# A change to a kernel

A Trainium2 kernel in raw Bass. Each change is traced through the code before it is run; then its result is given, and at the end why.

## The inputs

From the reference program:

~~~python
D_MODEL = 1024
BATCH = 1
SEQ = 1024
DEPTH = 1
DEC_BATCH = 8
DEC_SEQ = 8
PAST_LEN = 4096
PAGE_SIZE = 128
MLA_HEADS = 8
NOPE_DIM = 64
ROPE_DIM = 32
V_DIM = 64
Q_LORA = 384
KV_LORA = 256
MLA_WIDTH = MLA_HEADS * V_DIM
MLA_SCALE = (NOPE_DIM + ROPE_DIM) ** -0.5
ROPE_THETA = 10000.0
Q_BLOCK = 128
CONV_DIM = D_MODEL // 2
CONV_WIDTH = 3
MEM_LEN = 256
X_HEADS = 4
X_HEAD_DIM = 128
X_WIDTH = X_HEADS * X_HEAD_DIM
X_SCALE = X_HEAD_DIM ** -0.5
N_BRANCH = 3
NORM_EPS = 1e-6
DEEPNORM_ALPHA = (2 * DEPTH) ** 0.25
DEEPNORM_BETA = (8 * DEPTH) ** -0.25
NEG_INF = -1e30
SPLIT_SIZES = (Q_LORA, KV_LORA, ROPE_DIM, MLA_WIDTH,
               CONV_DIM, CONV_DIM, CONV_DIM, CONV_DIM,
               X_WIDTH, X_WIDTH, N_BRANCH * D_MODEL)
IN_COLS = int(sum(SPLIT_SIZES))
SPLIT_POINTS = tuple(int(v) for v in np.cumsum(SPLIT_SIZES)[:-1])
kernel_name = "hybrid_mla_shortconv_memxattn_step"
~~~

The reference program's inputs, by name, type and shape:

~~~text
x_prompt: float32 [1, 1024, 1024]
x_sample: float32 [8, 8, 1024]
mem_prompt: float32 [1, 256, 1024]
cache_ckv: float32 [1, 320, 128, 256]
cache_kr: float32 [1, 320, 128, 32]
cache_conv: float32 [1, 8, 2, 512]
cache_mem_k: float32 [1, 8, 256, 4, 128]
cache_mem_v: float32 [1, 8, 256, 4, 128]
page_table: int32 [8, 32]
w_in: float32 [1, 1024, 7328]
q_norm_g: float32 [1, 384]
kv_norm_g: float32 [1, 256]
w_uq: float32 [1, 384, 768]
w_uk: float32 [1, 256, 8, 64]
w_uv: float32 [1, 256, 8, 64]
conv_w: float32 [1, 3, 512]
w_mk: float32 [1, 1024, 512]
w_mv: float32 [1, 1024, 512]
w_p_mla: float32 [1, 512, 1024]
w_p_conv: float32 [1, 512, 1024]
w_p_x: float32 [1, 512, 1024]
w_o: float32 [1, 1024, 1024]
ln_g: float32 [1, 1024]
ln_b: float32 [1, 1024]
~~~

## The kernel

This version passes the check below. Parts that the changes do not touch are left out, as marked.

~~~python
from contextlib import ExitStack
import numpy as np
import concourse.bass as bass
from concourse import mybir
F32 = mybir.dt.float32
F32R = mybir.dt.float32r
I32 = mybir.dt.int32
ALU = mybir.AluOpType
ACT = mybir.ActivationFunctionType
AX = mybir.AxisListType.X
P = 128
BANK = 512
# ... lines 13 to 15 left out
SEQ, DECB, DECS, MEM = 1024, 8, 8, 256
CONV_W = 3
NS = DECB * DECS
T = SEQ + NS
NPT = SEQ // P
NT = NPT + 1
PAST, PAGE = 4096, 128
# ... lines 23 to 28 left out
MLAW, CONVD, XH, XD = H * VD, D // 2, 4, 128
# ... lines 30 to 51 left out
def rows(i):
    return P if i < NPT else NS
# ... lines 54 to 57 left out
        self.nc, self.at = nc, at
# ... lines 59 to 65 left out
def project_latents(nc, ps, a, k, at):
# ... lines 67 to 86 left out
    assert w_at + 4 * (2 * QT * H * QK + 4 * CT * H * VD) <= w_at + 8 * KT * LAT
# ... lines 88 to 104 left out
    assert k["qkv_at"] + 3 * size <= w_at + 8 * KT * LAT and k["w_end"] + size <= k["top"] - 4 * 3 * P
# ... lines 106 to 111 left out
    with ExitStack() as c:
# ... lines 113 to 128 left out
        block = c.enter_context(nc.Block())
        @block.sync
        def _(sp):
# ... lines 132 to 155 left out
            def x_dma(i):
                if i >= 2:
                    sp.wait_ge(turned, i - 1)
                src = a["x_prompt"][0, i * P:(i + 1) * P] if i < NPT else a["x_sample"].rearrange("b s d -> (b s) d")
# ... lines 160 to 324 left out
        def _(dve):
# ... lines 326 to 337 left out
            def make(n):
# ... lines 339 to 343 left out
                elif n < 4:
# ... lines 345 to 403 left out
            for tt, r in ((slice(0, NPT), P), (slice(NPT, NT), NS)):
# ... lines 405 to 409 left out
            dve.tensor_tensor(kr[:, 0:NPT], krt[:, 0:NPT], krs[:, 0:NPT], ALU.add)
            dve.tensor_tensor(kr[0:NS, NPT], krt[0:NS, NPT], krs[0:NS, NPT], ALU.add)
            make(NGR // 2 + 6)
            dve.wait_ge(normed, NT)
            dve.tensor_copy(k["cn"][:, :], tok[0:NS, NPT, QL:QL + KVL])
# ... lines 415 to 445 left out
def make_qkv(nc, ps, a, k, at, block):
    uqh, uql, kvh, kvl, kr, tok = k["uqh"], k["uql"], k["kvh"], k["kvl"], k["kr"], k["tok"]
    assert at <= k["qkv_at"] - 4 * (2 * QT * H * QK + 4 * CT * H * VD)
# ... lines 449 to 452 left out
    assert m.at <= k["high"]
# ... lines 454 to 460 left out
    assert m.at <= k["top"] - 4 * 3 * P
    order = [NPT] + list(range(NPT))
    LAST = NPT
    with ExitStack() as c:
# ... lines 465 to 483 left out
        def _(sp):
            sp.dma_start(a["new_ckv_p"][0, 0].rearrange("(t p) c -> p t c", p=P),
                         tok[:, 0:NPT, QL:QL + KVL]).then_inc(out, 16)
            sp.dma_start(a["new_ckv_s"][0].rearrange("b s c -> (b s) c"),
                         tok[0:NS, NPT, QL:QL + KVL]).then_inc(out, 16)
            sp.dma_start(a["new_kr_p"][0, 0].rearrange("(t p) c -> p t c", p=P), kr[:, 0:NPT, :]).then_inc(out, 16)
            sp.dma_start(a["new_kr_s"][0].rearrange("b s c -> (b s) c"), kr[0:NS, NPT, :]).then_inc(out, 16)
            sp.wait_ge(out, 64)
        @block.tensor
        def _(pe):
            def turn(p):
# ... lines 495 to 503 left out
                if i == NPT:
# ... lines 505 to 561 left out
        def _(act):
            def hi(p):
# ... lines 564 to 571 left out
                if i < NPT:
# ... lines 573 to 577 left out
            def keep_q(p):
# ... lines 579 to 581 left out
                for half in range(2):
                    cols = slice(half * 4 * QK, (half + 1) * 4 * QK)
                    last = nc.scalar.activation(k["q"][:, i, cols] if i < NPT else k["q_s"][:, cols],
# ... lines 585 to 618 left out
        def _(dve):
# ... lines 620 to 631 left out
            def rope(p):
# ... lines 633 to 637 left out
                qr = (k["q"][:, i, :] if i < NPT else k["q_s"][:, :]).rearrange("p (h n) -> p h n", n=QK)[:, :, NOPE:QK]
# ... lines 639 to 668 left out
def prompt_attention(nc, ps, a, k, at, block):
    m = Map(nc, k["y_at"])
    k["w_mk"] = m("p4_w_mk", [P, KT, XW])
    k["mem"] = Map(nc, k["top"])("p4_mem", [P, MEM // P, D])
    m = Map(nc, at)
    qh, ql, kh, kl = k["split"]
    PR, PT, LAG = 8, 4, 3
    QB = 2 * P
    pr = m("p3_pr", [P, PR, SEQ])
    pt = m("p3_pt", [P, PT, BANK])
    low = m("p3_low", [VD, 2, QB])
    nmax, tot, rec = m("p3_nmax", [P, PR]), m("p3_tot", [P, PR]), m("p3_rec", [P, PR])
    assert m.at <= k["split_at"]
    blocks = [(h, j) for h in range(H) for j in BLOCKS]
    NB = len(blocks)
# ... lines 684 to 689 stand in the diff
    PAIRS = [[((0, 0), (0, 1)), ((0, 2), (0, 3))], [((1, 0), (2, 0))], [((2, 1), (2, 2))], [((3, 0), (3, 1))]]
    def pairs(g):
        if not 0 <= g < NB:
            return []
        return [[("chunk", g - g % 4 + b, m) for b, m in pair] for pair in PAIRS[g % 4]]
    def chunks(g):
        return [item for pair in pairs(g) for item in pair]
    by_pe = lambda g: [item for item in turns(g) if item[2] < 2]
    ring = []
    for g in range(NB + LAG):
        ring += chunks(g - LAG)[:2] + by_pe(g) + chunks(g - LAG)[2:]
    place = {r: p for p, r in enumerate(ring)}
    chunk_no = {r: c for c, r in enumerate([r for r in ring if r[0] == "chunk"])}
# ... lines 703 to 707 left out
        both = [(2 * m, 0), (2 * m, 1), (2 * m + 1, 0), (2 * m + 1, 1)]
        return both if m < j else [both[0], both[1], both[3]]
    with ExitStack() as c:
# ... lines 711 to 713 left out
        scored, masked, maxed, exped, recd, normed = (sem("scored"), sem("masked"), sem("maxed"), sem("exped"),
# ... lines 715 to 718 left out
        def wait_out(eng, item):
            if item[0] == "turn":
                eng.wait_ge(lo_done, turn_no[item] + 1)
            else:
                eng.wait_ge((pt_act, pt_dve)[chunk_no[item] % 2], chunk_no[item] // 2 + 1)
# ... lines 724 to 741 left out
        def _(pe):
# ... lines 743 to 748 left out
                    i = (part % 2) * 4 + j
                    src = k["q"][:, i, n * QK:(n + 1) * QK]
                    last = pe.transpose(ps[0:QK, 4 + p % 2, j * P:(j + 1) * P], src, k["ident"][:, :])
                last.then_inc(turned, 1)
            def turn_probs(item):
                _, g, m = item
                p = place[item]
                wait_out(pe, ring[p - 2])
                if m == 0:
                    pe.wait_ge(normed, 2 * g + 2)
                for x, (kt, e) in enumerate(members(item)):
                    last = pe.transpose(ps[:, 4 + p % 2, x * P:(x + 1) * P],
                                        pr[:, (2 * g + e) % PR, kt * P:(kt + 1) * P], k["ident"][:, :])
# ... lines 762 to 774 stand in the diff
                q = slice(i * P, (i + 1) * P)
                for ck in range(i // 4 + 1):
                    k0, kn = ck * BANK, min(BANK, (i + 1) * P - ck * BANK)
                    for j, (x, w) in enumerate(((qh, kh), (qh, kl), (ql, kh))):
                        last = pe.matmul(ps[:, b + ck, 0:kn], x[:, s, q], w[:, s, k0:k0 + kn],
                                         start=(j == 0), stop=(j == 2))
                last.then_inc(scored, 1)
            def values(item):
                _, g, m = item
                h, j = blocks[g]
                c = chunk_no[item]
                wait_out(pe, item)
                if c == 0:
                    pe.wait_ge(k_kept, H)
                    pe.wait_ge(v_kept, NPT)
# ... lines 790 to 798 left out
            for g in range(NB + LAG):
# ... lines 800 to 805 left out
                if g == 0:
                    pe.wait_ge(k_kept, 6)
                    keys_product(pe, ps, k, 6)
                    pe.wait_ge(v_kept, NPT)
# ... lines 810 to 824 left out
        def _(act):
            def high(item):
                if item[2] < 2:
                    act.wait_ge(turned, place[item] + 1)
                else:
                    act.wait_ge(k_kept, H // 2 + item[1] // 2 + 1)
                if item[1] >= 2:
                    act.wait_ge(scored, (item[1] - 1) * NPT)
                src, hi, _ = turn_ends(item)
                nc.scalar.activation(hi, src, ACT.Copy).then_inc(hi_done, 1)
            def keep(item):
                c = chunk_no[item]
                act.wait_ge(turned, place[item] + 1)
                if c >= PT:
                    act.wait_ge(valued, c - PT + 1)
# ... lines 840 to 846 stand in the diff
                    act.wait_ge(recd, n - PR + 1)
                src = ps[:, b:b + n_chunks(n), :].rearrange("p b w -> p (b w)")
                nc.scalar.activation(pr[:, n % PR, 0:w], src[:, 0:w], ACT.Exp, bias=nmax[:, n % PR:n % PR + 1],
                                     accum_out=tot[:, n % PR:n % PR + 1]).then_inc(exped, 1)
            def keep_low(g):
                q0 = 0 if blocks[g][1] else P
                act.wait_ge(valued, chunk_no[("chunk", g, blocks[g][1])] + 1)
                if g >= 2:
                    act.wait_ge(y_done, g - 1)
                nc.scalar.activation(low[:, g % 2, q0:QB], ps[VD:2 * VD, 6 + g % 2, q0:QB], ACT.Copy).then_inc(low_done, 1)
            for g in range(NB + LAG + 1):
                mine = [item for item in chunks(g - LAG) if chunk_no[item] % 2 == 0]
                if 1 <= g <= NB:
                    exp(2 * g - 1)
# ... lines 861 to 863 left out
                for item in mine[:1]:
                    keep(item)
# ... lines 866 to 869 left out
                for item in mine[1:]:
                    keep(item)
                if g > LAG:
                    keep_low(g - LAG - 1)
        @block.vector
        def _(dve):
            def lower(item):
                dve.wait_ge(hi_done, turn_no[item] + 1)
                src, hi, lo = turn_ends(item)
                dve.tensor_tensor(lo, src, f32(hi), ALU.subtract).then_inc(lo_done, 1)
            def keep(item):
                c = chunk_no[item]
                dve.wait_ge(turned, place[item] + 1)
                if c >= PT:
                    dve.wait_ge(valued, c - PT + 1)
# ... lines 885 to 891 stand in the diff
                src = ps[:, b:b + n_chunks(n), :].rearrange("p b w -> p (b w)")
                dve.tensor_tensor(src[:, w - P:w], src[:, w - P:w], k["causal"][:, :], ALU.add).then_inc(masked, 1)
                dve.wait_ge(masked, n + 1)
                dve.tensor_reduce(nmax[:, n % PR:n % PR + 1], src[:, 0:w], AX, ALU.max, negate=True).then_inc(maxed, 1)
            def recip(n):
                dve.wait_ge(exped, n + 1)
                if n >= PR:
                    dve.wait_ge(normed, n - PR + 1)
                dve.reciprocal(rec[:, n % PR:n % PR + 1], tot[:, n % PR:n % PR + 1]).then_inc(recd, 1)
            def join(g):
                h, j = blocks[g]
                q0 = 0 if j else P
                out = k["y_mla"][(h % 2) * VD:(h % 2 + 1) * VD, h // 2, j * QB:(j + 1) * QB]
                if g == 0:
# ... lines 906 to 911 left out
            for g in range(NB + LAG + 1):
# ... lines 913 to 917 left out
                for item in mine[:1]:
                    keep(item)
# ... lines 920 to 925 left out
                for item in mine[1:]:
                    keep(item)
# ... lines 928 to 930 left out
        def _(pool):
            for n in range(NU):
                w = (units[n][1] + 1) * P
# ... lines 934 to 938 left out
S, LAG, AHEAD, NSC, IN_FLIGHT = 4, G, 6, G + 4, 4
# ... lines 940 to 942 left out
def decode_space(nc, k, at):
# ... lines 944 to 952 left out
    assert m.at <= e["end"]
# ... lines 954 to 997 left out
def cross_prompt(nc, ps, a, k, at, e, clear_old):
# ... lines 999 to 1009 left out
    assert m.at <= k["dec_at"]
# ... lines 1011 to 1013 left out
    assert m.at <= TOP - 4 * 2 * CT * H * VD
    KV_BANK, LAT_BANK, KT_BANK = ((7, 4), (5, 6)), (1, 2), (0, 3)
    units = [(4 * b + i, h) for b in range(NPT // 4) for h in range(XH) for i in range(4)]
    NU = len(units)
    k["y_x_rest"] = (*units[NU - 4], 5 + (NU // 4 - 1) % 2)
    with ExitStack() as c:
# ... lines 1020 to 1029 left out
        scored, maxed, exped, recd = sem("scored"), sem("maxed"), sem("exped"), sem("recd")
        normed, p_turned, pt_done = sem("normed"), sem("p_turned"), sem("pt_done")
        o_done, y_kept, q_stored = sem("o_done"), sem("y_kept"), sem("q_stored")
        block = c.enter_context(nc.Block())
# ... lines 1034 to 1056 left out
        def _(pe):
# ... lines 1058 to 1104 left out
            def scores(n):
                i, h = units[n]
                if n >= 3:
                    pe.wait_ge(exped, n - 2)
# ... lines 1109 to 1119 left out
            def values(f):
                _, h = units[4 * f]
# ... lines 1122 to 1124 left out
                if f >= 2:
                    pe.wait_ge(y_kept, f - 1)
# ... lines 1127 to 1129 left out
                last.then_inc(o_done, 1)
            for n in range(NU + 6):
                if n < NU:
                    scores(n)
                if 3 <= n < NU + 3:
# ... lines 1135 to 1138 left out
        def _(act):
# ... lines 1140 to 1157 left out
            def exp(n):
# ... lines 1159 to 1162 left out
                nc.scalar.activation(pr[:, n % PR, :], ps[:, n % 3, 0:MEM], ACT.Exp, bias=nmax[:, n % PR:n % PR + 1],
                                     accum_out=tot[:, n % PR:n % PR + 1]).then_inc(exped, 1)
            def keep_probs(pair):
                f = pair // 2
                act.wait_ge(p_turned, 2 * pair + 2)
                if f >= 2:
                    act.wait_ge(o_done, f - 1)
# ... lines 1170 to 1172 left out
            def keep_y(f):
                i, h = units[4 * f]
                act.wait_ge(o_done, f + 1)
                nc.scalar.activation(k["y_x"][:, h, i * P:i * P + BANK], ps[:, 5 + f % 2, :], ACT.Copy).then_inc(y_kept, 1)
            for n in range(NU + 6):
                if n < NU:
                    exp(n)
                if n >= 4 and n % 2 == 0 and n - 4 < NU:
                    keep_probs((n - 4) // 2)
                if n >= 11 and n % 4 == 3 and n // 4 - 2 < NU // 4 - 1:
                    keep_y(n // 4 - 2)
        @block.vector
        def _(dve):
# ... lines 1186 to 1230 left out
            for n in range(NU + 1):
                if n < NU:
                    dve.wait_ge(scored, n + 1)
                    if n >= PR:
                        dve.wait_ge(exped, n - PR + 1)
                    dve.tensor_reduce(nmax[:, n % PR:n % PR + 1], ps[:, n % 3, 0:MEM], AX, ALU.max,
                                      negate=True).then_inc(maxed, 1)
                if n:
                    q = (n - 1) % PR
                    dve.wait_ge(exped, n)
# ... lines 1241 to 1282 left out
def late_space(nc, k, e, at, dec_at):
# ... lines 1284 to 1286 left out
    assert m.at <= k["dec_at"]
    m = Map(nc, at)
    late["q"] = m("p6_q", [P, DECB, XH, P // XH])
    assert m.at <= at + 4 * (2 * NT * ROPE + CT * NS + NS + KVL) == dec_at
# ... lines 1291 to 1300 left out
    def x_free(blk, part):
        lo = x_at + X_AT[blk, part] * X_BLOCK
        size = 4 * ROWK * KVL
        assert e["raw_r_end"] <= lo and lo + X_BLOCK <= e["end"] + NAT * size
# ... lines 1305 to 1309 left out
def decode_attention(nc, ps, a, k, at, e, late, clear_old):
# ... lines 1311 to 1334 left out
    assert m.at <= k["kv_at"]
    with ExitStack() as c:
# ... lines 1337 to 1339 left out
        upper, shifted, low_max, maxed, exped = (sem("upper"), sem("shifted"), sem("low_max"), sem("maxed"),
                                                 sem("exped"))
# ... lines 1342 to 1348 left out
        block = c.enter_context(nc.Block())
# ... lines 1350 to 1374 left out
        def _(pe):
            def turn_side(j):
# ... lines 1377 to 1380 left out
                pe.wait_ge(exped, j * (G + 1) + 1)
# ... lines 1382 to 1384 left out
                if 0 < j < DECB - 1:
                    last = turn_out(j - 1)
                last.then_inc(side_turned, 1)
            def turn_out(b):
                pe.wait_ge(o_normed, b + 1)
                for t in range(CT):
                    last = pe.matmul(ps[:, SIDE, (1 + t) * R:(2 + t) * R], on[:, t * P:(t + 1) * P], pair_id[:, :],
                                     start=True, stop=True)
                return last
# ... lines 1394 to 1428 left out
            def turn_probs(p):
                pe.wait_ge(exped, p // G * (G + 1) + 3 + p % G)
# ... lines 1431 to 1455 left out
            for n in range(0, NG, S):
# ... lines 1457 to 1464 left out
                elif p > 0 and p % G == 0:
# ... lines 1466 to 1479 left out
            for p in range(NG - G, NG, 2):
# ... lines 1481 to 1483 left out
                if p == NG - G:
                    pe.wait_ge(side_kept, DECB)
                    turn_out(DECB - 2).then_inc(o_turned, 1)
            pe.wait_ge(o_placed, 1)
            turn_out(DECB - 1).then_inc(o_turned, 1)
# ... lines 1489 to 1498 left out
        def _(act):
# ... lines 1500 to 1513 left out
            def exps(b, g):
# ... lines 1515 to 1519 left out
                nc.scalar.activation(x, x, ACT.Exp, bias=nmax[0:r, b % 2:b % 2 + 1],
                                     accum_out=tots[0:r, b % 2, g + 1:g + 2]).then_inc(exped, 1)
# ... lines 1522 to 1547 left out
        def _(dve):
# ... lines 1549 to 1567 left out
            def keep_scores(n):
# ... lines 1569 to 1576 left out
                if g == G - 1:
# ... lines 1578 to 1591 left out
                    elif b >= 2:
                        dve.wait_ge(exped, (b - 1) * (G + 1))
# ... lines 1594 to 1601 left out
            def total(b):
                s = b % 2
                one = lambda x, lo, hi: x[lo:hi, s:s + 1]
                dve.wait_ge(exped, (b + 1) * (G + 1))
# ... lines 1606 to 1685 left out
NGRP, NPROD, NW, RAW, RST = 24, 7, 3, 3, 7
X_OF = (B11, T1, T2, B21, T3, B22, T4)
A11, S1, S2, A12, S3, S4, A22 = range(NPROD)
# ... lines 1689 to 1692 left out
def merge_space(nc, k, at, late):
# ... lines 1694 to 1710 left out
    assert m.at <= late["x_at"]
# ... lines 1712 to 1727 left out
def w_source(e, q):
# ... lines 1729 to 1735 left out
    return {A11: raw_half(e, 2 * g, 0), A12: raw_half(e, 2 * g + 1, 0), A22: raw_half(e, 2 * g + 1, 1)}[i]
def wait_raw(eng, e, n):
    eng.wait_ge(e["w_got"][n % RAW], 16 * (n // RAW + 1))
def wait_source(eng, e, q):
    if q >= NQ1:
        wait_raw(eng, e, RU1 + (q - NQ1) // 2)
        return
    g, i = divmod(q, NPROD)
    if i in (A11, A12, A22):
        wait_raw(eng, e, 2 * g + (i != A11))
    else:
        eng.wait_ge(e["s_done"], 4 * g + (S1, S2, S3, S4).index(i) + 1)
# ... lines 1748 to 1754 left out
def w_sum(dve, e, g, i):
# ... lines 1756 to 1763 left out
    elif i == S2:
# ... lines 1765 to 1768 left out
    elif i == S3:
        dve.wait_ge(e["w_lo"], NPROD * g + S1 + 1)
        dve.wait_ge(e["s_done"], 4 * g + 2)
        op = dve.tensor_tensor(first[:, :, :], raw_half(e, n, 0), raw_half(e, n, 1), ALU.subtract)
    else:
        dve.wait_ge(e["w_lo"], NPROD * g + S2 + 1)
        op = dve.tensor_tensor(second[:, :, :], raw_half(e, n + 1, 0), second[:, :, :], ALU.subtract)
    op.then_inc(e["s_done"], 1)
def wait_raw_free(sp, e, n):
    if n < RAW:
        return
    old = n - RAW
    if old < RU1:
        g = old // 2
        sp.wait_ge(e["s_done"], 4 * g + 3 + old % 2)
# ... lines 1784 to 1790 stand in the diff
    cc, ccT, cw = Map(nc, cc_at)("p6_cc", [2 * DECB, CONVD]), e["ccT"], e["cw"]
    groups = merge_groups()
    MT = MEM // P
    R = P // XH
    kv_late = m("p6_kv", [P, DECB - FIRST, 2, MT, XW])
    kT = m("p6_kT", [P, 2, XH, MEM])
    q = e["q"]
    pr = m("p6_pr", [P, 2, MEM])
    assert m.at <= e["cw_end"] - 4 * (4 * 2 * DECB + 16) and e["cw_end"] <= k["kv_at"] < e["x_at"] < cc_at
    m = Map(nc, k["small_at"])
    pt = m("p6_pt", [P, 2, MT, P])
    o = m("p6_o", [P, 2, XD])
    nmax, tot, rec = m("p6_nmax", [P, 2]), m("p6_tot", [P, 2]), m("p6_rec", [P, 2])
    assert m.at <= k["y_at"]
    def kv(b):
        if b < KV_EARLY:
            return e["kv"][:, b]
        return e["kv_mid"][:, b - KV_EARLY] if b < FIRST else kv_late[:, b - FIRST]
    with ExitStack() as c:
        sem = lambda n: k["sem"]("p6_" + n)
        kv_in = k["kv_early"] + [sem(f"kv_in{b}") for b in range(FIRST, DECB)]
        k_turned, kt_low, kt_high, scored, maxed, exped, recd = (
            sem("k_turned"), sem("kt_low"), sem("kt_high"), sem("scored"), sem("maxed"), sem("exped"), sem("recd"))
        p_turned, pt_done, o_done, o_kept, o_turned, y_kept = (sem("p_turned"), sem("pt_done"), sem("o_done"),
# ... lines 1815 to 1821 stand in the diff
                    stage(b)
        @block.sync
        def _(sp):
            for b in range(FIRST, DECB):
                load_mem(sp, a, kv(b), b, kv_in[b])
            sp.dma_start(cc[:, :], a["cache_conv"][0].rearrange("b k c -> (b k) c")).then_inc(got, 16)
            for w in range(CONV_W):
                sp.dma_start(cw[:, w, :], a["conv_w"][0, w].rearrange("(t p) -> p t", p=P),
                             allow_slow_non_contiguous=True).then_inc(got, 16)
            load_x(sp, k, e, B21, 1)
            load_x(sp, k, e, T3, 1)
            for n in range(2):
                sp.wait_ge(o_done, KV_EARLY + n + 1)
                load_raw(sp, a, e, groups, n)
# ... lines 1836 to 1838 left out
        def _(pe):
# ... lines 1840 to 1849 left out
            def scores(b):
                pe.wait_ge(kt_low, b + 1)
                pe.wait_ge(kt_high, b + 1)
                if b:
                    pe.wait_ge(exped, b)
# ... lines 1855 to 1858 left out
            def turn_probs(b):
                pe.wait_ge(exped, b + 1)
# ... lines 1861 to 1865 left out
            def values(b):
# ... lines 1867 to 1872 left out
                                         kv(b)[:, 1, j, h * XD:(h + 1) * XD], start=(j == 0), stop=(j == MT - 1),
                                         tile_position=(0, h * R))
                last.then_inc(o_done, 1)
            def turn_out(b):
                pe.wait_ge(o_kept, b + 1)
                if not b:
                    pe.wait_ge(y_copied, 1)
                if b:
                    pe.wait_ge(y_kept, b)
                pe.transpose(ps[:, 7, 0:P], o[:, b % 2, :], k["ident"][:, :]).then_inc(o_turned, 1)
            def turn_conv():
                pe.wait_ge(got, 16 * (1 + CONV_W))
                pe.wait_ge(kt_low, DECB - 1)
                for j in range(4):
                    last = pe.transpose(ps[:, 0, j * 2 * DECB:(j + 1) * 2 * DECB], cc[:, j * P:(j + 1) * P],
                                        k["ident"][0:2 * DECB, 0:2 * DECB])
                last.then_inc(cc_turned, 1)
            for r in range(DECB + 4):
                in_step(((r, turn), (r - 1, scores), (r - 2, turn_probs), (r - 3, values), (r - 4, turn_out)))
                if r == DECB + 1:
                    turn_conv()
        @block.scalar
        def _(act):
            def keys(b):
                act.wait_ge(k_turned, b + 1)
                if b >= 2:
                    act.wait_ge(scored, b - 1)
                nc.scalar.activation(kT[:, b % 2, 2:4, :].rearrange("p h w -> p (h w)"), ps[:, 2 * (b % 2) + 1, :],
                                     ACT.Copy).then_inc(kt_high, 1)
            def exps(b):
                act.wait_ge(maxed, b + 1)
                if b >= 2:
                    act.wait_ge(p_turned, b - 1)
                    act.wait_ge(recd, b - 1)
                nc.scalar.activation(pr[:, b % 2, :], ps[:, 4, 0:MEM], ACT.Exp, bias=nmax[:, b % 2:b % 2 + 1],
                                     accum_out=tot[:, b % 2:b % 2 + 1]).then_inc(exped, 1)
            def keep_probs(b):
                act.wait_ge(p_turned, b + 1)
                if b >= 2:
                    act.wait_ge(o_done, b - 1)
# ... lines 1913 to 1922 left out
            act.wait_ge(o_done, KV_EARLY + KV_MID)
            w_high(nc, act, e, 0)
            act.wait_ge(cc_turned, 1)
            nc.scalar.activation(ccT[:, :, :].rearrange("p j w -> p (j w)"), ps[:, 0, 0:8 * DECB], ACT.Copy
                                 ).then_inc(cc_kept, 1)
        @block.vector
        def _(dve):
# ... lines 1930 to 1935 left out
            def maxima(b):
                dve.wait_ge(scored, b + 1)
                if b >= 2:
                    dve.wait_ge(exped, b - 1)
                dve.tensor_reduce(nmax[:, b % 2:b % 2 + 1], ps[:, 4, 0:MEM], AX, ALU.max, negate=True
                                  ).then_inc(maxed, 1)
            def inverse(b):
                dve.wait_ge(exped, b + 1)
# ... lines 1944 to 1946 left out
            def normalise(b):
                dve.wait_ge(o_done, b + 1)
# ... lines 1949 to 1951 left out
                dve.tensor_scalar(o[:, b % 2, :], ps[:, 6, 0:XD], rec[:, b % 2:b % 2 + 1], None, ALU.mult
                                  ).then_inc(o_kept, 1)
            def keep_y(b):
                dve.wait_ge(o_turned, b + 1)
                src = ps[:, 7, 0:P].rearrange("p (h w) -> p h w", w=R)
                dve.tensor_copy(k["y_x"][:, :, SEQ + b * DECS:SEQ + (b + 1) * DECS], src[:, :, 0:DECS]).then_inc(y_kept, 1)
            for r in range(DECB + 4):
                in_step(((r, keys), (r - 1, maxima), (r - 3, normalise), (r - 2, inverse), (r - 4, keep_y)))
                if r in (5, 7):
                    split_low(dve, e, (r - 5) // 2)
                if r == DECB + 2:
                    dve.wait_ge(k_turned, FIRST + 1)
                    w_sum(dve, e, 0, S1)
# ... lines 1965 to 1971 stand in the diff
    temp = {0: e["s1"], 1: e["p5"], 2: e["u2"]}
    x_at = e["x_at"]
    block_at = lambda blk, part: x_at + X_AT[blk, part] * X_BLOCK
    slabs = lambda name, places, shape, dt=F32: [Map(nc, at)(f"{name}{n}", shape, dt) for n, at in enumerate(places)]
    mt = Map(nc, x_at)("p7_mt", [P, KT, T])
    mh = Map(nc, x_at)("p8_mh", [P, KT, T], F32R)
    assert x_at + 4 * KT * T == block_at(T2, 1) == block_at(B22, 0) + X_BLOCK
    set0 = [block_at(B11, 0) + 4 * T * z for z in range(8)]
    set1 = [block_at(B21, 0) + 4 * T * z for z in range(6)] + [block_at(T3, 1) + 4 * T * z for z in range(2)]
    uh = [slabs(f"p7_uh{z}_", at[:4], [P, T], F32R) for z, at in enumerate((set0, set1))]
    ul = [slabs(f"p7_ul{z}_", at[4:], [P, T], F32R) for z, at in enumerate((set0, set1))]
    ring_at = [block_at(T2, 0), block_at(T2, 0) + 4 * T, block_at(T2, 1), block_at(T2, 1) + 4 * T]
    ring = slabs("p7_ring", ring_at, [P, T])
# ... lines 1985 to 1987 left out
    assert slab_at[4] + 4 * T <= x_at
# ... lines 1989 to 1998 left out
    assert t.at <= set0[-1] + 4 * T
# ... lines 2000 to 2004 left out
    assert t.at <= k["y_at"]
# ... lines 2006 to 2012 left out
    STARTS = (A11, S1, A12)
# ... lines 2014 to 2028 left out
    with ExitStack() as c:
# ... lines 2030 to 2033 left out
        added = [sem("c11_kept"), sem("c22_kept"), sem("c12_kept")]
        c21_kept, sg_done, gate_done, used = sem("c21_kept"), sem("sg_done"), sem("gate_done"), sem("used")
        g_out = [sem(f"g_out{z}") for z in range(RST)]
        u_out = [sem("u_out0"), sem("u_out1")]
        conv_step, silu, cleared = sem("conv_step"), sem("silu"), sem("cleared")
        piece_done, freed, summed, zed = sem("piece_done"), sem("freed"), sem("summed"), sem("zed")
        ring_in, gy_in, u1_in = [sem(f"ring_in{z}") for z in range(4)], [sem(f"gy_in{d}") for d in range(4)], sem("u1_in")
        uh_done, ul_done, mh_done, ml_done = sem("uh_done"), sem("ul_done"), sem("mh_done"), sem("ml_done")
        oh_done, ol_done, raw_o_in = sem("oh_done"), sem("ol_done"), [sem("raw_o_in0"), sem("raw_o_in1")]
        ln_in, out_c, shifted = sem("ln_in"), k["stored"][2], sem("shifted")
        w_o_in, m_whole = sem("w_o_in"), sem("m_whole")
        r_in, out = [sem("r_in0"), sem("r_in1")], k["stored"][3:5]
        st_turned, st_kept = sem("st_turned"), sem("st_kept")
# ... lines 2047 to 2053 stand in the diff
            s = slot_of(g, o, second)
            if kinds[g] != "gate":
                if s >= RST:
                    eng.wait_ge(used, s - RST + 1)
            elif s < RST:
                eng.wait_ge(used, USED)
            else:
                eng.wait_ge(g_out[s % RST], 16 * (s // RST))
        def wait_gates(eng, places):
            for z in places:
                eng.wait_ge(g_out[z], 16 * sum(s % RST == z for s in range(4 * (NGRP - GATES))))
        def dest(g, o, second=0):
            tile, half = tile_half(o)
            if kinds[g] == "c":
                return cols(co[:, tile, :], half)
            return slots[:, slot_of(g, o, second) % RST]
        def wait_dest(eng, g, o):
            if kinds[g] == "c":
                if groups[g][2]:
                    eng.wait_ge(u_out[tile_half(o)[0]], 16)
            else:
                wait_slot(eng, g, o)
        @block.sync
        def _(sp):
# ... lines 2078 to 2099 left out
                        sp.wait_ge(freed, NP * (p - 3))
                    sp.dma_start(ring[p % 4][:, :], k["g_kept"][BRANCHES[bi], d]).then_inc(ring_in[p % 4], 16)
                    return
                if d >= 4:
                    sp.wait_ge(gy_in[d - 4], 16)
                if d >= 6:
                    sp.wait_ge(freed, NP * (2 * KT - 2 + d - 6 + 1))
                sp.dma_start(gy[d][:, :], k["g_kept"][BRANCHES[bi], d]).then_inc(gy_in[d % 4], 16)
            def load_w_o(t):
                if t < 2:
                    sp.wait_ge(freed, NP * (2 * KT - 3 + t))
                else:
                    sp.wait_ge(ol_done, t - 1)
                sp.dma_start(raw_o[t % 2][:, :], a["w_o"][0][t * P:(t + 1) * P]).then_inc(raw_o_in[t % 2], 16)
# ... lines 2114 to 2119 stand in the diff
                if g and groups[g - 1][:2] == ("z", 1):
                    store_u(g - 1, 0)
                    store_u(g - 1, 1)
                next_raw(2 * g + 4)
                if g >= GATES:
                    store_gate(g, 0)
                    store_gate(g, 1)
                    if g == NGRP - 1:
                        for p in range(4):
                            load_gate(p)
                    store_gate(g, 2)
                    store_gate(g, 3)
            next_raw(RU1 + 3)
            sp.wait_ge(ul_done, 4)
# ... lines 2134 to 2177 left out
                if i + 2 < NT:
                    r_dma(i + 2)
                sp.wait_ge(ready, i + 1)
                if i < NT - 1:
                    sp.dma_start(x_src(i, "y_p", "y_s"), hb[0:rows(i), i % 2, :]).then_inc(out[i % 2], 16)
            for part, half in two:
                sp.dma_start(x_src(NT - 1, "y_p", "y_s")[:, half], hb[part, (NT - 1) % 2, 0:BANK]
                             ).then_inc(out[(NT - 1) % 2], 16)
            sp.wait_ge(out_c, 32)
            sp.wait_ge(out[0], 16 * ((NT + 1) // 2 + 1))
            sp.wait_ge(out[1], 16 * (NT // 2))
        @block.tensor
        def _(pe):
            def product(g, i):
                q = NPROD * g + i
                if g == 0:
                    if X_OF[i] in T_ORDER:
                        pe.wait_ge(e["t_low"], T_ORDER.index(X_OF[i]) + 1)
                    else:
                        pe.wait_ge(e["x_in"][X_OF[i]], e["x_all"][X_OF[i]])
                if i == A11 and g >= 2:
                    pe.wait_ge(c21_kept, g - 1)
                elif i == S1 and g:
                    pe.wait_ge(added[2], g)
                elif i == S2:
                    pe.wait_ge(kept[0], g + 1)
                elif i == A12 and g:
                    pe.wait_ge(added[0], g)
                elif i == S3:
                    pe.wait_ge(kept[2], g + 1)
                elif i == S4:
                    pe.wait_ge(kept[1], g + 1)
                elif i == A22:
                    pe.wait_ge(added[1], g + 1)
                pe.wait_ge(w_hi, q + 1)
                pe.wait_ge(w_lo, q + 1)
                xh, xl = x[X_OF[i]]
                lo = banks(g, CHAIN[i]).start
                for z in range(2):
                    for t in range(KH):
                        for n, (part, v) in enumerate(((0, xh), (0, xl), (1, xh))):
                            last = pe.matmul(ps[:, lo + z, 0:PW], w[:, q % NW, part, t, :], v[:, t, z * PW:(z + 1) * PW],
                                             start=(i in STARTS and t == 0 and n == 0), stop=(t == KH - 1 and n == 2),
                                             skip_group_check=(i not in STARTS))
                last.then_inc(prod_done, 1)
            for g in range(NGRP):
                for i in range(NPROD):
                    product(g, i)
            for p in range(NJ):
                bi = p // KT
                q = NQ1 + p
                pe.wait_ge(w_hi, q + 1)
                pe.wait_ge(w_lo, q + 1)
                for n, (t0, tn) in enumerate(PIECES):
                    g = NP * p + n
                    if g == 0:
                        pe.wait_ge(c21_kept, NGRP - 1)
                        pe.wait_ge(added[0], NGRP)
                    elif g == 4:
                        pe.wait_ge(added[2], NGRP)
                    elif g == 6:
                        pe.wait_ge(added[1], NGRP)
                        pe.wait_ge(c21_kept, NGRP)
                    elif g >= 8:
# ... lines 2242 to 2251 left out
            for i in range(NT):
# ... lines 2253 to 2255 left out
                elif i == 1:
# ... lines 2257 to 2262 left out
                if i == NT - 1:
# ... lines 2264 to 2269 left out
                    last.then_inc(o_done, 1)
# ... lines 2271 to 2282 left out
                last.then_inc(o_done, 1)
        @block.scalar
        def _(act):
            def keep(g, i):
# ... lines 2287 to 2303 left out
                func = ACT.Sigmoid if kinds[g] == "gate" else ACT.Copy
                nc.scalar.activation(dest(g, 3), sums(g, 0), func).then_inc(c21_kept, 1)
            def u_high(bi, j):
                if bi == 0:
                    act.wait_ge(prod_done, NQ1 - NPROD + S1 + 1)
                elif bi == 1:
                    act.wait_ge(prod_done, NQ1 - NPROD + S3 + 1)
                else:
                    act.wait_ge(u1_in, 64)
                    act.wait_ge(piece_done, NP * KT)
                if bi < 2:
                    act.wait_ge(used, USED)
                nc.scalar.activation(uh[bi % 2][j][:, :], u_src[bi][:, j, :], ACT.Copy).then_inc(uh_done, 1)
            def w_o_high(t):
# ... lines 2318 to 2323 stand in the diff
            for g in range(NGRP):
                for i in range(NPROD):
                    q = NPROD * g + i
                    act.wait_ge(prod_done, q + 1)
                    if i < 3:
                        keep(g, i)
                    elif i > 3:
                        sigmoid(g, i - 4)
                    if i == A22:
                        last_block(g)
                    w_high(nc, act, e, q + NW)
                    if g == 0 and i == 3:
                        split_high(nc, act, e, 3)
                    if g == NGRP - 1 and i in (2, 3):
# ... lines 2338 to 2343 left out
                    u_high(2, p - 9)
                if p >= 2 * KT:
                    d = p - 2 * KT
                    w_o_high(d)
                    act.wait_ge(zed, d + 1)
                    nc.scalar.activation(mh[:, d, :], stage[:, d % 2, :], ACT.Copy).then_inc(mh_done, 1)
                if p + NW < NJ:
                    act.wait_ge(piece_done, NP * (p + 1))
                    w_high(nc, act, e, NQ1 + p + NW)
            for i in range(NT):
                r = rows(i) if i < NT - 1 else P
                act.wait_ge(eps_in, i + 1)
                if i >= 2:
                    act.wait_ge(rstd, i - 1)
# ... lines 2358 to 2363 stand in the diff
        def _(dve):
            def add(g, o):
                chain, i, part = ((2, A12, 0), (0, S3, 1), (1, S4, 2))[o]
                dve.wait_ge(prod_done, NPROD * g + i + 1)
                dve.wait_ge(kept[part], g + 1)
                wait_dest(dve, g, o)
                dve.tensor_tensor(dest(g, o), sums(g, chain), temp[part][:, :, :], ALU.add).then_inc(added[o], 1)
            n_silu = [0]
            n_conv = [0]
            def finish(g, o):
                kind, br, j, _ = groups[g]
                tile, half = tile_half(o)
                if kind in ("c", "gate"):
                    return
# ... lines 2378 to 2393 left out
                elif kind == "b":
# ... lines 2395 to 2436 left out
                                  ).then_inc(ul_done, 1)
            def w_o_low(t):
                dve.wait_ge(oh_done, t + 1)
                if t == 0:
                    dve.wait_ge(ul_done, 12)
                dve.tensor_tensor(ol[t][:, :], raw_o[t % 2][:, :], f32(oh[t][:, :]), ALU.subtract).then_inc(ol_done, 1)
            def m_low(d):
                dve.wait_ge(mh_done, d + 1)
                dve.tensor_tensor(ml[d][:, :], stage[:, d % 2, :], f32(mh[:, d, :]), ALU.subtract).then_inc(ml_done, 1)
            def lower(q):
                if NW <= q < NQ:
                    dve.wait_ge(w_hi, q + 1)
                    if q == NW:
# ... lines 2450 to 2455 stand in the diff
            w_sum(dve, e, 0, S2)
            dve.wait_ge(cleared, 1)
            for g in range(NGRP):
                q = NPROD * g + NW
                if g:
                    finish(g - 1, 2)
                    lower(q + A22 - NPROD)
                    finish(g - 1, 3)
                w_sum(dve, e, g, S3)
                if g == 0:
                    split_low(dve, e, 2)
                if kinds[g] == "b":
                    convolve(g, 0)
                lower(q + A11)
# ... lines 2470 to 2477 left out
                lower(q + A12)
# ... lines 2479 to 2543 left out
            for i in range(NT):
# ... lines 2545 to 2552 left out
                dve.wait_ge(o_done, i + 1)
# ... lines 2554 to 2576 left out
def hybrid_step(nc, a):
    with ExitStack() as c:
        ps = c.enter_context(nc.psum_tensor("ps", [P, 8, BANK], F32))
        keep = Map(nc, (nc.sbuf_base + 63) // 32 * 32)
# ... lines 2581 to 2587 left out
        stored = [c.enter_context(nc.semaphore(f"stored{j}")) for j in range(5)]
        kv_early = [c.enter_context(nc.semaphore(f"kv_early{b}")) for b in range(KV_EARLY + KV_MID)]
        k = {"ident": keep("ident", [P, P]), "sem": sem, "stored": stored, "kv_early": kv_early}
# ... lines 2591 to 2596 left out
        small = keep.at
        k |= {"ssq": keep("ssq", [P, NT, 2]), "q_s": keep("q_s", [NS, H * QK]), "qx_s": keep("qx_s", [P, XH, NS])}
        k["small_at"] = small
        k["y_at"] = keep.at
        early = Map(nc, keep.at)
        k["y_x"], k["y_mla"] = keep("y_x", [P, XH, T]), keep("y_mla", [P, H // 2, T])
        k["tok"] = early("tok", [P, NT, LAT])
        k["low"] = early.at
        k["high"] = keep.at
        k["top"] = TOP - 4 * (QT * H * QK + 2 * CT * H * VD)
        attn = Map(nc, keep.at)
# ... lines 2608 to 2615 left out
        k["q"] = attn("q", [P, NPT, H * QK])
        k["kT"] = attn("kT", [P, H // 2, SEQ])
        k["gh"] = attn("gh", [P, CT, SEQ], F32R)
        k["v"] = attn("v", [P, NPT, H, VD])
        with nc.Block() as block:
            make_qkv(nc, ps, a, k, attn.at, block)
            prompt_attention(nc, ps, a, k, attn.at, block)
        old += sems
        k["dec_at"] = cross_at + 64 * 1024
        k["kv_at"], k["keys_at"] = decode_at + DEC_SPACE, decode_at
        k["q_rows_at"] = k["kv_at"] + 4 * KV_EARLY * 2 * (MEM // P) * XW
        early = decode_space(nc, k, k["dec_at"])
        before = len(sems)
        cross_prompt(nc, ps, a, k, cross_at, early, clear_old)
        old.clear()
        old += sems[before:]
# ... lines 2632 to 2639 stand in the diff
    pos[NPT, :NS] = np.tile(PAST + np.arange(DECS, dtype=np.float32), DECB)
    freq = np.float32(10000.0) ** (-np.arange(HALF, dtype=np.float32) * np.float32(2.0 / ROPE))
    ang = (pos[..., None] * freq[None, None, :]).astype(np.float32)
    cos, sin = np.cos(ang), np.sin(ang)
    cos = np.concatenate([cos, cos], -1).transpose(1, 0, 2)
    sin = np.concatenate([-sin, sin], -1).transpose(1, 0, 2)
    q = np.arange(P)
    causal = np.where(q[None, :] > q[:, None], NEG, 0.0)
    new = np.full((H, DECS, DECB, DECB, DECS), NEG)
    for b in range(DECB):
        for s in range(DECS):
            new[:, s, b, b, :s + 1] = 0.0
    new = new.reshape(H * DECS, DECB, NS)
    row_in = (np.arange(P) % RPP)[:, None]
# ... lines 2654 to 2676 left out
~~~

## The check

Each version is built for the chip and then run in the instruction-level simulator with its race detector on. The run must end, and the outputs must be finite and agree with the reference within bounds. A version can fail by a data race, a semaphore race, a deadlock, NaN or inf, wrong values, a read of memory that it has not written, or a refusal by the build. The simulator fills memory that was never written with NaN and refuses most reads of bytes that still belong to an earlier tile.

## Change 1, to the kernel above

~~~diff
--- before.py
+++ after.py
@@ -684,6 +684,10 @@
     units = [(h, 2 * j + e) for h, j in blocks for e in range(2)]
     NU = len(units)
     n_chunks = lambda n: units[n][1] // 4 + 1
+    BANKS = (0, 2, 0, 1, 2, 0, 2, 3)
+    bank_of = lambda n: BANKS[n % NPT]
+    after = lambda n: n - (2, 2, 2, 3, 3, 2, 2, 3)[n % NPT]
+    assert all(n_chunks(n) == 1 for n in range(NU) if n % NPT in (2, 3, 6, 7))
     def turns(g):
         h = g // 4 + 1
         return [("turn", h, part) for part in ((1,), (2, 3), (0,), ())[g % 4]] if g < NB and h < H else []
@@ -762,13 +766,13 @@
                 last.then_inc(turned, 1)
             def scores(n):
                 h, i = units[n]
-                s, b = h % 2, 2 * (n % 2)
+                s, b = h % 2, bank_of(n)
                 if h and n % NPT == 0:
                     pe.wait_ge(lo_done, 4 * h - 1)
                 elif h and n % NPT == 2:
                     pe.wait_ge(lo_done, 4 * h)
                 if n >= 2:
-                    pe.wait_ge(exped, n - 1)
+                    pe.wait_ge(exped, after(n) + 1)
                 elif n == 0:
                     pe.wait_ge(k["h_low"], len(HEAD_PARTS))
                     pe.wait_ge(k["first_low"], 2)
@@ -840,7 +844,7 @@
                 src, dst = chunk_ends(item)
                 nc.scalar.activation(dst, src, ACT.Copy).then_inc(pt_act, 1)
             def exp(n):
-                w, b = (units[n][1] + 1) * P, 2 * (n % 2)
+                w, b = (units[n][1] + 1) * P, bank_of(n)
                 act.wait_ge(maxed, n + 1)
                 if n >= PR:
                     act.wait_ge(turned, block_end[(n - PR) // 2])
@@ -885,7 +889,7 @@
                 src, dst = chunk_ends(item)
                 dve.tensor_copy(dst, src).then_inc(pt_dve, 1)
             def row_max(n):
-                w, b = (units[n][1] + 1) * P, 2 * (n % 2)
+                w, b = (units[n][1] + 1) * P, bank_of(n)
                 dve.wait_ge(scored, n + 1)
                 if n >= PR:
                     dve.wait_ge(exped, n - PR + 1)
@@ -1784,7 +1788,7 @@
         sp.wait_ge(e["w_lo"], NPROD * g + (A22 if old % 2 else A11) + 1)
     else:
         sp.wait_ge(e["w_lo"], NQ1 + 2 * (old - RU1) + 2)
-def cross_decode(nc, ps, a, k, at, e):
+def cross_decode(nc, ps, a, k, at, e, block):
     m = Map(nc, e["kv_rest"])
     FIRST = KV_EARLY + KV_MID
     cc_at = e["x_at"] + 2 * X_BLOCK - 4 * CONVD
@@ -1815,7 +1819,7 @@
                                                                sem("o_kept"), sem("o_turned"), sem("y_kept"))
         got = sem("got")
         cc_turned, cc_kept, y_copied = sem("cc_turned"), sem("cc_kept"), sem("y_copied")
-        block = c.enter_context(nc.Block())
+        e["cross_out"], e["cross_conv"], e["cross_y"] = o_done, cc_kept, y_kept
         def in_step(stages):
             for b, stage in stages:
                 if 0 <= b < DECB:
@@ -1965,7 +1969,7 @@
         @block.gpsimd
         def _(pool):
             w_low(nc, pool, e, 0)
-def merge(nc, ps, a, k, e):
+def merge(nc, ps, a, k, e, block):
     groups = merge_groups()
     x, w, wr, slots, co, pp, pd = e["x"], e["w"], e["wr"], e["slots"], e["co"], e["pp"], e["pd"]
     ccT, cw, st = e["ccT"], e["cw"], e["st"]
@@ -2047,7 +2051,11 @@
         o_done, h_done, stat, var, eps_in, root, rstd, scaled, ready = (
             sem("o_done"), sem("h_done"), sem("stat"), sem("var"), sem("eps_in"), sem("root"), sem("rstd"),
             sem("scaled"), sem("ready"))
-        block = c.enter_context(nc.Block())
+        cross_out, cross_conv, cross_y = e["cross_out"], e["cross_conv"], e["cross_y"]
+        def wait_cross(eng):
+            eng.wait_ge(cross_out, DECB)
+            eng.wait_ge(cross_conv, 1)
+            eng.wait_ge(cross_y, DECB)
         def x_src(i, p, s):
             return a[p][0, i * P:(i + 1) * P] if i < NPT else a[s].rearrange("b s d -> (b s) d")
         def wait_slot(eng, g, o, second=0):
@@ -2114,6 +2122,7 @@
             def next_raw(n):
                 wait_raw_free(sp, e, n)
                 load_raw(sp, a, e, groups, n)
+            wait_cross(sp)
             next_raw(2)
             for g in range(NGRP):
                 next_raw(2 * g + 3)
@@ -2318,6 +2327,7 @@
                 act.wait_ge(raw_o_in[t % 2], 16 * (t // 2 + 1))
                 act.wait_ge(piece_done, 2 * NP * KT)
                 nc.scalar.activation(oh[t][:, :], raw_o[t % 2][:, :], ACT.Copy).then_inc(oh_done, 1)
+            wait_cross(act)
             w_high(nc, act, e, 1)
             w_high(nc, act, e, 2)
             split_high(nc, act, e, 2)
@@ -2358,6 +2368,7 @@
                 nc.scalar.activation(rt[0:r, i % 2:i % 2 + 1], ve[0:r, i % 2:i % 2 + 1], ACT.Sqrt).then_inc(root, 1)
         @block.gpsimd
         def _(pool):
+            wait_cross(pool)
             for q in range(1, NW):
                 w_low(nc, pool, e, q)
         @block.vector
@@ -2450,6 +2461,7 @@
                         dve.wait_ge(w_lo, NW)
                     dve.tensor_tensor(w[:, q % NW, 1], w_source(e, q), f32(w[:, q % NW, 0]), ALU.subtract
                                       ).then_inc(w_lo, 1)
+            wait_cross(dve)
             for z in range(2):
                 last = dve.memset(pp[z][:, 0:2], 0.0)
             last.then_inc(cleared, 1)
@@ -2632,8 +2644,9 @@
         late = late_space(nc, k, early, keep.at, decode_at)
         decode_attention(nc, ps, a, k, decode_at, early, late, clear_old)
         shared = merge_space(nc, k, keep.at, late)
-        cross_decode(nc, ps, a, k, keep.at, shared)
-        merge(nc, ps, a, k, shared)
+        with nc.Block() as block:
+            cross_decode(nc, ps, a, k, keep.at, shared, block)
+            merge(nc, ps, a, k, shared, block)
 def tables():
     pos = np.zeros((NT, P), np.float32)
     pos[:NPT] = np.arange(SEQ, dtype=np.float32).reshape(NPT, P)
~~~

### Trace

1. The diff, hunk by hunk.
   - 684: `BANKS`, `bank_of`, `after` and an assert, for the attention scores in PSUM banks 0-3.
   - 762: `scores` takes `bank_of(n)` and waits `exped` for `after(n) + 1`.
   - 840, 885: `exp` and `row_max` read from `bank_of(n)`.
   - 1784, 1965: `cross_decode` and `merge` take `block`.
   - 1815: `cross_decode` no longer makes its own Block and exports `o_done`, `cc_kept`, `y_kept`.
   - 2047: `merge` no longer makes its own Block and gains `wait_cross`, which waits 8, 1, 8.
   - 2114, 2318, 2358, 2450: `wait_cross` on sync, scalar, gpsimd and vector. The tensor queue gets none.
   - 2632: one Block around both functions.

2. Unit sizes. `BLOCKS` is not printed, but `PAIRS` lists chunks m=0..3 for block 0, m=0 for block 1, m=0..2 for block 2 and m=0,1 for block 3. That gives j = 3, 0, 2, 1, so the units n%8 have i = 6, 7, 0, 1, 4, 5, 2, 3. `n_chunks = i // 4 + 1` is 2, 2, 1, 1, 2, 2, 1, 1. The assert on 2, 3, 6, 7 therefore holds. Banks taken: n=0: 0,1; n=1: 2,3; n=2: 0; n=3: 1; n=4: 2,3; n=5: 0,1; n=6: 2; n=7: 3; n=8: 0,1; n=9: 2,3. The highest bank is 3.

3. Is each bank free when it is rewritten?
   - n=2, bank 0: last user 0, wait `exped >= 1`, enough.
   - n=3, bank 1: last user 0, `after` = 0, enough.
   - n=4, banks 2,3: last user 1, `after` = 1, enough.
   - n=5, banks 0,1: users 2 and 3, `after` = 3, enough.
   - n=6, bank 2: user 4, `after` = 4. n=7, bank 3: user 4, `after` = 4.
   - n=8, banks 0,1: user 5, `after` = 6, more than enough.
   - n=9, banks 2,3: users 6 and 7, `after` = 7.
   The pattern repeats with period 8, so the last unit, 63 (a 7), behaves as n=7 does. The exps increment `exped` in unit order, and an exp follows the mask and the maximum of its unit through `maxed`. The one-bank units put w at most 512 into one bank. This closes without a race.

4. Does the looser wait take away some other order? `after(n) <= n - 2`, so every wait is at most the old `n - 1`; no new cycle can come from it. Reuse of `nmax` is held by `dve.wait_ge(exped, n - PR + 1)`, of `pr` by `turned`, of `tot` by `recd`, and of the split operands by `scored, (item[1] - 1) * NPT`. The transposes use banks 4,5 and the values 6,7. Units 0 and 1 took all of banks 0-3 before as well, so their handover from `make_qkv` is unchanged. Closed.

5. Shared Block: vector, scalar, gpsimd and sync. Do `merge` accesses on these engines follow `cross_decode`? `o_done` reaches 8 after `values(7)`, so every mem-KV load has been consumed. `cc_kept` 1 follows `cc_turned`, and `turn_conv` waits `got` for 64, so `cc` and all three `cw` loads have landed. `y_kept` 8 follows `turn_out(7)`. These are the total counts of the printed increments, so no partial meeting is possible. The memset of `pp` follows `wait_cross(dve)`; `w_high(nc, act, e, 1)` follows `wait_cross(act)`; the pool loop follows its own. Some sync lines before `wait_cross(sp)` are left out and are not judged. None of the three semaphores depends on `merge`, so the waits cannot deadlock.

6. The tensor queue has no `wait_cross`. Which products are held indirectly? A product waits `w_hi >= q + 1`. For q >= 1 this needs `w_high(1)`, which ACT issues after `wait_cross(act)`. So S1 and everything later follow `cc_kept` and `y_kept`. Only q = 0, product(0, A11), is left.

7. What holds product(0, A11)? With g = 0 the `i == A11 and g >= 2` wait is skipped. It waits for B11 by `t_low` or `x_in`, then `w_hi >= 1` and `w_lo >= 1`. Those come from `w_high(nc, act, e, 0)` and `w_low(nc, pool, e, 0)`, both in `cross_decode`. The ACT queue reads:
   `act.wait_ge(o_done, KV_EARLY + KV_MID)`, `w_high(nc, act, e, 0)`, `act.wait_ge(cc_turned, 1)`, then the copy of `ps[:, 0, 0:8 * DECB]` into `ccT`.
   The increment of `w_hi` thus precedes the copy out of bank 0, and nothing in this chain says that the copy has ended.

8. Does PE's own order supply it? PE issues `turn_conv` at r = 9, `values(7)` and `turn_out(6)` at r = 10, and `turn_out(7)` at r = 11. The last waits `o_kept` 8 and `y_kept` 7, both from VectorE. None waits `cc_kept`. Likewise `keep_y(7)` may still read bank 7 after `turn_out(7)`. Being later on the PE queue orders product(0, A11) after the transpose, not after ACT's read of it.

9. Which banks does product(0, A11) write? `banks` is in left-out lines, but the waits constrain it. A11 of group g waits `c21_kept >= g - 1`, the release of group g-2, so chain 0 alternates between two pairs; `added[2]` releases chain 1 and `added[0]` chain 2. At the branch pieces, g == 0 waits `c21_kept, NGRP - 1` (group 22, the even pair) and `added[0]`; g == 4 waits `added[2]`; g == 6 waits `added[1]` and `c21_kept, NGRP` (group 23, odd). If pieces take banks in order, chain 1 is 4,5, the odd pair 6,7, and the even pair with chain 2 fills 0-3. The even pair is then 0,1 or 2,3, the first being the likelier start. At 2,3 the access would close, because `scores(7)` waited `kt_low` and `kt_high` 8.

10. On pair 0,1, A11 writes `ps[:, 0, 0:PW]` while ACT may read `ps[:, 0, 0:64]`: the same bytes and the same bank. The Trainium skill's PSUM page says the hardware does not arbitrate two engines in one bank and quadrant and raises `PSUM_COLLISION`. The overwritten transpose would also damage `ccT`. The removed Block had supplied the order; the waits put in its place miss this queue.

11. The score banks are sound, and the waits on the other engines cover what is printed. The open place is the first product on the tensor queue, which no printed wait orders behind the `ccT` copy. Its bank is inferred, not printed, which leaves a fair chance of a pass. The forecast is a PSUM race between product(0, A11) and the late read of bank 0; wrong convolution values would only come after it.

Verdict before the run: it fails with a data race (chance of passing: 37 in 100).

### Result

The version failed with a data race.

~~~text
PsumBankConflict: PSUM bank conflict (core 0): PE WRITE(ps) and the earlier Activation READ(ps) both use PSUM bank 0, partitions 0-31, and nothing orders them: the earlier instruction is Activation instruction #520 and engine PE is only synchronized with Activation instructions through #519.
Prior Instruction I-9193 : ACT Activation wait:S[p6_cc_turned]>=1 out=[dt.float32@p7_ccT_8790_set:[[64, 128], [1, 64]]] in=[dt.float32@ps_set:[[4096, 128], [1, 64]], 0, 1, 0] func=ActivationFunctionType.Copy  update:S[p6_cc_kept]++1
Current Instruction I-9853 :  PE Matmult wait:S[p7_w_lo]>=1 out=[dt.float32@ps_set:[[4096, 128], [1, 272]]] in=[dt.float32r@p7_x0_0_5795_set:[[2176, 128], [1, 272]], dt.float32r@p7_w_8782_set:[[3072, 128], [1, 128]]] start_tensor_calc=True stop_tensor_calc=False tile_size=(128, 128) tile_position=(0, 0) 
~~~

## Trying a fix

Steps 6 to 10 found it: I-9193 is ACT's `ccT` copy, instruction #520, and I-9853 is `product(0, A11)` in bank 0, with PE ordered only through #519. PE needs `cc_kept` before its first product; `wait_cross(pe)` supplies that, and `y_kept` for bank 7.

~~~diff
--- before.py
+++ after.py
@@ -2230,4 +2230,5 @@
                                              skip_group_check=(i not in STARTS))
                 last.then_inc(prod_done, 1)
+            wait_cross(pe)
             for g in range(NGRP):
                 for i in range(NPROD):
~~~

All five queues of `merge` now wait for `o_done` 8, `cc_kept` 1 and `y_kept` 8. Their increments come from `cross_decode` alone, earlier on PE, ACT and VectorE, so no cycle forms and the copy ends before bank 0 is rewritten. No space or count changes. The remaining risk is a second fault hidden by the first: an access in left-out lines that the removed Block boundary ordered and these three semaphores do not. A pass is the likelier outcome. Chance of passing: 80 in 100.

The patched version passed the check.

The patched version passes: PE now waits for `cc_kept` before A11. It was not run on a chip. The patch cures the fault but adds more order than needed. "`y_kept` for bank 7" names no gap: A11 starts in bank 0, `lo + z` adds only bank 1, and by step 6 S1 and later products already follow `y_kept`. Given up is the overlap of A11 with `keep_y(7)`. The Block merge and score banks stay.

## Why change 1 failed

A wait on `w_hi` and `w_lo` orders PE after what stood before their increments, and not after a later read on the same ACT queue. A new writer on another engine in the same bank and quadrant must be ordered after the last read: by a wait on that read's own increment, here `cc_kept`, or on an increment that is itself ordered after the read, as `w_high(nc, act, e, 1)` gives S1 and the later products, or by a Block boundary between them. This rule comes from the message and the code. In the kernel before change 1 the boundary between the two Blocks stood there.

On a chip the Trainium skill's PSUM page says two engines in one bank and quadrant raise `PSUM_COLLISION` and colliding reads mostly return wrong data; an overlap there would be harm. Not run.

The trace in hindsight. The forecast was right, by the right cause: steps 7 and 8 decided it, and they hold. Step 9 rested on the left-out `banks`; the message confirms bank 0. The patched version keeps `BANKS`, so the simulator accepts the score banks of steps 2 to 4.

To carry over. When two Blocks are merged into one, check on every engine's queue, the tensor queue included, that each access of the second part is ordered after the conflicting accesses of the first, PSUM banks included. A wait on each such access gives that order, and so does a wait on something ordered after it.
